# A change to a kernel

A Trainium2 kernel in raw Bass. Each change is traced through the code before it is run; then its result is given, and at the end why.

## The inputs

From the reference program:

~~~python
D_MODEL = 1024
BATCH = 1
SEQ = 512
DEPTH = 2
DEC_BATCH = 8
DEC_SEQ = 8
PAST_LEN = 4096
PAGE_SIZE = 128
D_PLE = 256
D_FF = 2816
D_HALF = D_MODEL // 2
H_A = 4
DK_A = D_HALF // H_A
DV_A = D_HALF // H_A
H_B = 4
DK_B = D_HALF // 2 // H_B
DV_B = D_HALF // H_B
GLA_RANK = 16
GLA_GATE_NORM = 16.0
H_C = 4
DK_C = D_MODEL // H_C
DV_C = 2 * D_MODEL // H_C
ROPE_THETA = 10000.0
CHUNK = 64
EPS = 1e-6
N_AB_LAYERS = (DEPTH + 1) // 2
N_RET_LAYERS = DEPTH // 2
AB_SIZES = (H_A * DK_A, H_A * DK_A, H_A * DV_A, H_A * DV_A,
            H_B * DK_B, H_B * DK_B, H_B * DV_B, GLA_RANK, H_B * DV_B)
RET_SIZES = (H_C * DK_C, H_C * DK_C, H_C * DV_C, H_C * DV_C)
kernel_name = "hgrn2_gla_retnet_macaron_step"
F32 = jnp.float32
_drawn_inputs = setup_inputs
def setup_inputs(seed: int = 0) -> dict:
    key = jax.random.key(seed)
    ks = iter(jax.random.split(key, 40))
    def nrm(shape, scale):
        return jax.random.normal(next(ks), shape, F32) * scale
    def gain(shape):
        return 1.0 + nrm(shape, 0.02)
    d_ab_in = sum(AB_SIZES)
    d_ret_in = sum(RET_SIZES)
    return {
        "x_prompt": nrm((BATCH, SEQ, D_MODEL), 1.0),
        "x_sample": nrm((DEC_BATCH, DEC_SEQ, D_MODEL), 1.0),
        "state_hgrn": nrm((N_AB_LAYERS, DEC_BATCH, H_A, DK_A, DV_A), 0.5),
        "state_gla": nrm((N_AB_LAYERS, DEC_BATCH, H_B, DK_B, DV_B), 0.5),
        "state_ret": nrm((N_RET_LAYERS, DEC_BATCH, H_C, DK_C, DV_C), 0.5),
        "p_prompt": nrm((DEPTH, BATCH, SEQ, D_PLE), 1.0),
        "p_sample": nrm((DEPTH, DEC_BATCH, DEC_SEQ, D_PLE), 1.0),
        "norm_ffn1": gain((DEPTH, D_MODEL)),
        "ffn1_w_in": nrm((DEPTH, D_MODEL, 2 * D_FF), D_MODEL ** -0.5),
        "ffn1_w_out": nrm((DEPTH, D_FF, D_MODEL), D_FF ** -0.5),
        "norm_mix": gain((DEPTH, D_MODEL)),
        "ab_w_in": nrm((N_AB_LAYERS, D_MODEL, d_ab_in), D_MODEL ** -0.5),
        "ab_w_gk2": nrm((N_AB_LAYERS, GLA_RANK, H_B * DK_B), GLA_RANK ** -0.5),
        "ab_b_gk": nrm((N_AB_LAYERS, H_B * DK_B), 0.1),
        "hgrn_lb_logits": nrm((N_AB_LAYERS + 1, H_A * DK_A), 0.5),
        "ab_gn_hgrn": gain((N_AB_LAYERS, DV_A)),
        "ab_gn_gla": gain((N_AB_LAYERS, DV_B)),
        "ab_w_out": nrm((N_AB_LAYERS, H_A * DV_A + H_B * DV_B, D_MODEL), D_MODEL ** -0.5),
        "ret_w_in": nrm((N_RET_LAYERS, D_MODEL, d_ret_in), D_MODEL ** -0.5),
        "ret_gn": gain((N_RET_LAYERS, DV_C)),
        "ret_w_out": nrm((N_RET_LAYERS, H_C * DV_C, D_MODEL), (H_C * DV_C) ** -0.5),
        "norm_ffn2": gain((DEPTH, D_MODEL)),
        "ffn2_w_in": nrm((DEPTH, D_MODEL, 2 * D_FF), D_MODEL ** -0.5),
        "ffn2_w_out": nrm((DEPTH, D_FF, D_MODEL), D_FF ** -0.5),
        "norm_ple": gain((DEPTH, D_MODEL)),
        "ple_w_gate": nrm((DEPTH, D_MODEL, D_MODEL), D_MODEL ** -0.5),
        "ple_w_proj": nrm((DEPTH, D_PLE, D_MODEL), D_PLE ** -0.5),
        "norm_final": gain((D_MODEL,)),
    }
def setup_inputs(seed=0):
    import zlib
    import numpy as np
    out = dict(_drawn_inputs(seed))
    spreads = {}
    factors = {'norm_ffn1': 3.616,
     'ab_gn_hgrn': 20.274,
     'ab_gn_gla': 20.114,
     'ret_gn': 61.032,
     'norm_ffn2': 5.853,
     'norm_ple': 64.0,
     'norm_final': 9.657}
    for name, (base, spread) in spreads.items():
        noise = np.random.default_rng([zlib.crc32(name.encode()), seed]).standard_normal(out[name].shape)
        drawn = base * np.exp(spread * noise) if base else spread * noise
        out[name] = __import__('jax').numpy.asarray(drawn.astype(out[name].dtype))
    for name, factor in factors.items():
        out[name] = (out[name] * factor).astype(out[name].dtype)
    return out
~~~

## The kernel

This version passes the check below. Parts that the changes do not touch are left out, as marked.

~~~python
import numpy as np
import concourse.bass as bass
import concourse.mybir as mybir
F32 = mybir.dt.float32
F32R = mybir.dt.float32r
I32 = mybir.dt.int32
ALU = mybir.AluOpType
ACT = mybir.ActivationFunctionType
P = 128
D = 1024
NB = D // P
TP, TS = 512, 64
T = TP + TS
TH = T // 2
NBAT, LS = 8, 8
DFF = 2816
FF_PARTS = (8, 8, 6)
H = 4
# ... lines 19 to 30 left out
class Lin:
# ... lines 32 to 37 left out
    def div(self, d):
        assert self.k % d == 0
        return Lin(self.c // d, self.k // d, self.i, self.start)
    def mod(self, d):
        assert self.k % d == 0
        return self.c % d
# ... lines 44 to 49 left out
def count(name, n):
    n = n if isinstance(n, Lin) else Lin(n)
    assert n.lowest() >= 0 and (not n.k or n.lowest() > 0 or name in FROM_ONE), name
    return (n + 1 if name in FROM_ONE else n).value()
def two(ap):
    return ap.rearrange("p (a b) -> p a b", a=2)
def build(nc, d, out):
# ... lines 57 to 69 left out
    rinv = sb("rinv", [T])
    rms = sb("rms", [T])
# ... lines 72 to 80 left out
    bgk = small[:, 6:8]
# ... lines 82 to 102 left out
    z1 = sb("z1", [T])
    s1 = sb("s1", [T])
    s2 = sb("s2", [T])
# ... lines 106 to 113 left out
    go = sb("go", [T])
    decay = sb("decay", [2, T])
# ... lines 116 to 119 left out
    S0 = sb("S0", [NBAT, P])
    Sn = sb("Sn", [NBAT, P])
# ... lines 122 to 127 stand in the diff
    gk2 = sq[0:16, 0, 0:2 * P]
    at[0] = free
# ... lines 130 to 132 left out
    kdm = sb("kdm", [NBAT, 2 * P], where=free)
# ... lines 134 to 157 left out
    ps = nc.alloc_psum_tensor("ps", [P, 8, 512], F32)
    sems = {}
    def S(name):
        if name not in sems:
            sems[name] = nc.alloc_semaphore(name)
        return sems[name]
# ... lines 164 to 167 left out
    phases, n, u, g, norm, ffj, ffu = [], 0, 0, 0, 0, 0, 0
# ... lines 169 to 186 left out
    def ready_k(eng, ns, u, i):
        u = u + -2
        if ns == 1:
            eng.wait_ge(S("k_ready"), count("k_ready", Lin(1, 1, i, 1)))
        else:
            eng.wait_ge(S(f"taken{u.mod(2)}"), count(f"taken{u.mod(2)}", u.div(2) + 1))
    def ready_q(eng, ns, u, i):
# ... lines 194 to 196 left out
        else:
            eng.wait_ge(S(f"taken{(u + 1).mod(2)}"), count(f"taken{(u + 1).mod(2)}", (u + 1).div(2) + 1))
# ... lines 199 to 230 left out
    def _(pe):
# ... lines 232 to 242 left out
        def unit(n, u, rhs, K, w0=0, before=None, between=None, ks=None):
            pe.wait_ge(S("lo_made"), count("lo_made", n + 1))
            s = u.mod(2)
            pe.wait_ge(S(f"taken{s}"), count(f"taken{s}", u.div(2)))
# ... lines 247 to 274 left out
        def gated_group(ns, n, u, i, pair, previous_norm, following=True):
            G = lambda name, k: group_count(name, ns, i, pair, k)
            rows = [slice(0, P)] if ns == 1 else [slice(0, 64), slice(64, P)]
            def scores(lev):
                if lev == 0:
                    ready_k(pe, ns, u, i)
                    ready_q(pe, ns, u, i)
                    ka, qa = gk[:, :], gq[:, :]
                else:
                    pe.wait_ge(S("qu"), count("qu", G("qu", lev)))
                    ka, qa = gk[:, :], qu[:, lev % 2, :]
                    if lev > 1:
                        pe.wait_ge(S("kl"), count("kl", G("kl", lev - 1)))
                        ka = kl[:, lev % 2, :]
                for s in range(ns):
                    j = lev * ns + s
                    bank = 4 + j % 2
                    if j >= 2:
                        pe.wait_ge(S("picked"), count("picked", G("picked", j - 1)))
                    else:
                        pe.wait_ge(S("orms"), count("orms", G("orms", 0)))
                    for c in range(CH):
                        t = slice(c * P, (c + 1) * P)
                        last = nc.tensor.matmul(ps[:, bank, t], lhsT=ka[rows[s], t], rhs=qa[rows[s], t],
                                                start=True, stop=True)
                    if lev <= 3:
                        t = slice(TP, T)
                        o = 256 * s + 64 * lev
                        if j:
                            pe.wait_ge(S("picked"), count("picked", G("picked", j)))
                        last = nc.tensor.matmul(ps[0:TS, 6, o:o + TS], lhsT=ka[rows[s], t], rhs=qa[rows[s], t],
                                                start=True, stop=True)
                    last.then_inc(S("scores"), 1)
# ... lines 308 to 321 left out
            def turn_v(s, uv, prompt):
                if prompt:
                    pe.wait_ge(S(f"taken{uv.mod(2)}"), count(f"taken{uv.mod(2)}", uv.div(2) + 1))
                turn_tiles(vf, prompt)
# ... lines 326 to 370 left out
            if ns == 1:
                between = {
# ... lines 373 to 379 left out
            else:
                between = {
# ... lines 382 to 412 left out
        def retention_head(n, u, i, before_last=False, last_head=False):
            R = lambda k, per: Lin(k, per, i)
            def turn_k(kk):
                pe.wait_ge(S("rturned_out"), count("rturned_out", R(kk, 6)))
                if kk == 0:
                    pe.wait_ge(S("rot_k0"), count("rot_k0", R(1, 1)))
                    pe.wait_ge(S("rot_k1"), count("rot_k1", R(1, 1)))
                for c in range(CH):
                    nc.tensor.transpose(ps[:, 7, c * P:(c + 1) * P], rk[:, kk, c * P:(c + 1) * P], ident[:, :])
                nc.tensor.transpose(ps[0:TS, 6, 0:P], rk[:, kk, TP:T], ident[:, :]).then_inc(S("rturned"), 1)
            def turn_v(vb):
                pe.wait_ge(S(f"taken{(u + vb).mod(2)}"), count(f"taken{(u + vb).mod(2)}", (u + vb).div(2) + 1))
                pe.wait_ge(S("rturned_out"), count("rturned_out", R(2 + vb, 6)))
                for c in range(CH):
                    nc.tensor.transpose(ps[:, 7, c * P:(c + 1) * P], rv[:, vb % 2, c * P:(c + 1) * P], ident[:, :])
                nc.tensor.transpose(ps[0:TS, 6, 0:P], rv[:, vb % 2, TP:T], ident[:, :]).then_inc(S("rturned"), 1)
            def scores(j):
                if j >= 2 and j < 4:
                    pe.wait_ge(S("ratt"), count("ratt", R(j - 1, 5)))
                if j == 4:
                    pe.wait_ge(S("rturned_out"), count("rturned_out", R(6, 6)))
                for kk in range(2):
                    if j < 4:
                        last = nc.tensor.matmul(ps[:, 4 + j % 2, 0:TP - P * j], lhsT=rk[:, kk, P * j:P * j + P],
                                                rhs=rq[:, kk, P * j:TP], start=(kk == 0), stop=(kk == 1))
                    else:
                        last = nc.tensor.matmul(ps[0:TS, 6, 0:TS], lhsT=rk[:, kk, TP:T], rhs=rq[:, kk, TP:T],
                                                start=(kk == 0), stop=(kk == 1))
                last.then_inc(S("rscores"), 1)
# ... lines 442 to 452 left out
            def prompt_state(kk):
                pe.wait_ge(S("ro_out"), count("ro_out", R(3 + kk, 5)))
# ... lines 455 to 465 left out
            def sequence(b, kk):
                if kk == 0:
                    pe.wait_ge(S(f"rS0_in{b % 4}"), count(f"rS0_in{b % 4}", Lin(16 * (b // 4 + 1), 32, i)))
# ... lines 469 to 474 left out
                    if b == NBAT - 1:
                        last.then_inc(S("ro_done"), 1)
                j = 2 * b + kk
                if j == 8:
                    pe.wait_ge(S("rstate_out"), count("rstate_out", R(2, 2)))
                elif j:
                    pe.wait_ge(S("rnew"), count("rnew", R(j if j < 8 else j - 1, 16)))
                bank = 5 if b >= 4 and kk == 0 else 7
                nc.tensor.matmul(ps[:, bank, :], lhsT=kdm[0:TS, b, kk * P:(kk + 1) * P],
                                 rhs=rvt[0:TS, CH, :], start=True, stop=True).then_inc(S("rkv"), 1)
            def mean():
                pe.wait_ge(S("rsummed"), count("rsummed", R(3, 3)))
                pe.wait_ge(S("rnew"), count("rnew", R(16, 16)))
                for a in range(2):
                    last = nc.tensor.matmul(ps[:, 4 + a, 0:TH], lhsT=ones[:, :], rhs=sqsum[:, a * TH:(a + 1) * TH],
                                            start=True, stop=True)
                last.then_inc(S("rmean"), 1)
            def variance():
                pe.wait_ge(S("rcent"), count("rcent", R(4, 4)))
                pe.wait_ge(S("rsqsum"), count("rsqsum", R(3, 3)))
                for a in range(2):
                    last = nc.tensor.matmul(ps[:, 4 + a, 0:TH], lhsT=ones[:, :], rhs=sqsum[:, a * TH:(a + 1) * TH],
# ... lines 497 to 506 stand in the diff
                (5, 2): [lambda: sequence(1, 0)], (5, 3): [lambda: sequence(1, 1), lambda: outputs(3)],
                (6, 0): [lambda: sequence(2, 0), lambda: prompt_state(0)], (6, 1): [lambda: sequence(2, 1)],
                (6, 2): [lambda: sequence(3, 0), lambda: prompt_state(1)], (6, 3): [lambda: sequence(3, 1)],
                (7, 0): [lambda: sequence(4, 0), lambda: sequence(4, 1)],
# ... lines 511 to 520 stand in the diff
                        step()
                return run
# ... lines 523 to 529 stand in the diff
        def projection(n, u, ready=None, between={}):
            for m in range(NB):
                wait = lambda k: pe.wait_ge(S("rmixl"), count("rmixl", ready(k)))
                if m == 0 and ready is None:
                    pe.wait_ge(S("rmixl"), count("rmixl", 4 * (H - 1)))
# ... lines 535 to 543 stand in the diff
        pe.wait_ge(S("ones"), count("ones", 1))
        for ph_ in phases:
# ... lines 546 to 552 stand in the diff
                    with pe.Fori(0 if part else 1, J // 2) as i:
                        for k in range(4):
# ... lines 555 to 560 left out
            elif ph_["kind"] == "ab":
                pe.wait_ge(S("ident_in"), count("ident_in", 16))
                first_unit(norm, n, u)
                unit(n + 1, u + 1, xin, NB)
                pe.wait_ge(S(f"taken{u.mod(2)}"), count(f"taken{u.mod(2)}", u.div(2) + 1))
                pe.wait_ge(S("gk2_in"), count("gk2_in", 16))
                for p in range(2):
                    for a in range(2):
                        last = nc.tensor.matmul(ps[:, 4 + 2 * p + a, 0:TH], lhsT=gk2[:, p * P:(p + 1) * P],
                                                rhs=lr[0:16, a * TH:(a + 1) * TH], start=True, stop=True)
                last.then_inc(S("gkz"), 1)
                unit(n + 2, u + 2, xin, NB)
                pe.wait_ge(S("gkz_out"), count("gkz_out", 2))
# ... lines 574 to 603 left out
    def _(act):
        def split(n, used):
# ... lines 606 to 610 left out
            nc.scalar.activation(wh[:, n.mod(2), :], raw[:, r, :], ACT.Copy).then_inc(S("hi_made"), 1)
# ... lines 612 to 627 left out
        def gated_group(ns, n, u, i, pair, previous, following):
# ... lines 629 to 638 left out
            def step(k):
                split(n + (k + 2), u + (k + 1))
            def taken(k):
                act.wait_ge(S(f"taken{(u + k).mod(2)}"), count(f"taken{(u + k).mod(2)}", (u + k).div(2) + 1))
# ... lines 643 to 649 left out
            def gate_sigmoid(s):
                taken(ns + s)
                if s:
                    act.wait_ge(S("gate"), count("gate", G("gate", s)))
# ... lines 654 to 663 stand in the diff
                turn_out(vt[:, 1], True)
                turn_out(vt[:, 1], False)
                heads_high(*previous)
                step(2)
                gate_sigmoid(0)
                step(3)
# ... lines 670 to 673 left out
            if following:
                step(2 * ns)
            turn_out(klt, False)
            if following == "hgrn":
                taken(2 * ns)
# ... lines 679 to 684 left out
            if following:
                step(2 * ns + 1)
            if following == "hgrn":
# ... lines 688 to 693 stand in the diff
        def query_sigmoid():
            nc.scalar.activation(gq[:, :], qz[:, :], ACT.Sigmoid).then_inc(S("sig"), 1)
        def head_root(ns, i, pair, s):
            G = lambda name, k: group_count(name, ns, i, pair, k)
            act.wait_ge(S("oss"), count("oss", G("oss", s + 1)))
            nc.scalar.activation(two(hsq[max(s, 0)]), ps[:, 4:6, 0:TH], ACT.Sqrt, bias=eps, scale=1.0 / P)\
# ... lines 700 to 707 left out
        def retention_head(n, u, i, before_last=False, last_head=False):
            R = lambda k, per: Lin(k, per, i)
            o = 8 if last_head else 12
            def step(k):
                split(n + (k + 2), u + (k + 1 if k < o else o + 2 * (k - o + 1)))
            def turned_v(vb):
                act.wait_ge(S("rturned"), count("rturned", R(3 + vb, 6)))
                nc.scalar.activation(rvt[:, 0:CH, vb * P:(vb + 1) * P],
                                     ps[:, 7, :].rearrange("p (c k) -> p c k", c=CH), ACT.Copy)
                nc.scalar.activation(rvt[0:TS, CH, vb * P:(vb + 1) * P], ps[0:TS, 6, 0:P], ACT.Copy)\
                    .then_inc(S("rturned_out"), 1)
            def silu(gb):
                act.wait_ge(S(f"taken{(u + 4 + gb).mod(2)}"),
                            count(f"taken{(u + 4 + gb).mod(2)}", (u + 4 + gb).div(2) + 1))
                nc.scalar.activation(rg[:, gb, :], rv[:, gb % 2, :], ACT.Silu).then_inc(S("rgate"), 1)
            def output(vb):
                act.wait_ge(S("ro_done"), count("ro_done", R(vb + 1, 5)))
# ... lines 725 to 738 stand in the diff
            turned_v(3)
            output(1)
            step(4)
# ... lines 742 to 744 left out
            step(5)
            silu(1)
            for kk in range(2):
                act.wait_ge(S("rstate"), count("rstate", R(kk + 1, 2)))
                nc.scalar.activation(rSt[:, kk, :], ps[:, 4 + kk, :], ACT.Copy).then_inc(S("rstate_out"), 1)
            step(6)
            silu(2)
            step(7)
            silu(3)
# ... lines 754 to 768 stand in the diff
            if last_head:
                step(10)
                step(11)
# ... lines 772 to 774 left out
            if not last_head:
                step(10)
                step(11)
                for k in range(12, 12 if before_last else 16):
                    step(k)
        act.wait_ge(S("small_in"), count("small_in", 32))
        act.wait_ge(S("lb_shift"), count("lb_shift", 1))
        nc.scalar.activation(lbe, lbe, ACT.Exp).then_inc(S("lb_exp"), 1)
# ... lines 783 to 787 left out
        for ph_ in phases:
            n, u, norm = Lin(ph_["n"]), Lin(ph_["u"]), ph_["norm"]
            norm_root(norm)
            def x_new(k):
                act.wait_ge(S(f"taken{(u + k).mod(2)}"), count(f"taken{(u + k).mod(2)}", (u + k).div(2) + 1))
            if ph_["kind"] == "ffn":
                j0 = ph_["j"]
                for part, J in enumerate(FF_PARTS):
                    with act.Fori(0, J // 2) as i:
                        for k in range(2):
# ... lines 798 to 800 left out
                            act.wait_ge(S(f"taken{uu.mod(2)}"), count(f"taken{uu.mod(2)}", uu.div(2) + 1))
                            act.wait_ge(S("gated"), count("gated", j))
                            nc.scalar.activation(fs[:, k, :], fa[:, k, :], ACT.Silu).then_inc(S("silu"), 1)
                            split(nn + 3, uu + 2)
                            act.wait_ge(S("gated"), count("gated", j + 1))
# ... lines 806 to 811 left out
                            norm_prep(norm + 1, m, lambda: x_new(m))
                    n, u = n + NB, u + NB
# ... lines 814 to 830 stand in the diff
                query_sigmoid()
                n, u = n + 3, u + 3
# ... lines 833 to 848 left out
            elif ph_["kind"] == "ret":
# ... lines 850 to 857 left out
                for m in range(NB):
                    if m % 2 == 1:
                        split(n + (14 + m // 2), u + (-NB + m + 1))
                    norm_prep(norm + 1, m, lambda: act.wait_ge(S(f"taken{(u + (-NB + m)).mod(2)}"), count(f"taken{(u + (-NB + m)).mod(2)}", (u + (-NB + m)).div(2) + 1)))
            else:
# ... lines 863 to 866 left out
                for m in range(NB):
                    split(n + (m + 2), u + (m + 1))
                    act.wait_ge(S(f"taken{(u + m).mod(2)}"), count(f"taken{(u + m).mod(2)}", (u + m).div(2) + 1))
# ... lines 870 to 877 left out
    def _(dve):
# ... lines 879 to 887 left out
        def scaled(dst, u):
            dve.wait_ge(S("unit"), count("unit", u + 1))
            nc.vector.tensor_tensor(two(dst), pair_of(u), two(rinv[:, :]), ALU.mult).then_inc(S(f"taken{u.mod(2)}"), 1)
        def add_to_x(m, u, scale):
            dve.wait_ge(S("unit"), count("unit", u + 1))
            nc.vector.scalar_tensor_tensor(out=two(x[:, m, :]), in0=pair_of(u), scalar=scale, in1=two(x[:, m, :]),
                                           op0=ALU.mult, op1=ALU.add).then_inc(S(f"taken{u.mod(2)}"), 1)
        def norm_low(norm, m):
# ... lines 896 to 898 left out
            nc.vector.scalar_tensor_tensor(out=xl[:, m, :], in0=x[:, m, :], scalar=gains[:, norm, m:m + 1],
                                           in1=xh[:, m, :], op0=ALU.mult, op1=ALU.subtract).then_inc(S("xl_made"), 1)
# ... lines 901 to 904 left out
        def gated_group(ns, n, u, i, pair, previous, following):
            G = lambda name, k: group_count(name, ns, i, pair, k)
            U = gU[:, :] if ns == 1 else decay[:, pair, :]
            def picked(lev):
                for s in range(ns):
# ... lines 910 to 912 left out
                    dve.wait_ge(S("scores"), reached)
# ... lines 914 to 930 left out
            def level(lev):
                h = 1 << (lev - 1)
                R = T if h <= 4 else TP
                if lev > 2:
                    dve.wait_ge(S("scores"), count("scores", G("scores", (lev - 1) * ns)))
# ... lines 936 to 947 left out
            def invert(quarter):
                if previous:
                    root_inverse(*previous, quarter)
            def gate_scaled(s):
                scaled(gate[:, s, :], u + (ns + s))
            def gated(s):
                dve.wait_ge(S("sig"), count("sig", G("sig", 4 if ns == 1 else s + 1)))
                nc.vector.tensor_tensor(gate[:, s, :], gate[:, s, :], s1[:, :], ALU.mult).then_inc(S("gate"), 1)
            level(1)
            level(2)
            invert(0)
            picked(0)
# ... lines 960 to 966 stand in the diff
            level(4)
            if ns == 2:
# ... lines 969 to 971 left out
                invert(3)
                picked(3)
                level(5)
                heads_output(*previous)
                split(n + 4)
                gate_scaled(0)
                gated(0)
# ... lines 979 to 984 left out
                gated(1)
            else:
                picked(3)
                invert(3)
# ... lines 989 to 994 stand in the diff
                gate_scaled(0)
                picked(5)
                level(7)
                gated(0)
            picked(6)
            dve.wait_ge(S("scores"), count("scores", G("scores", 7 * ns)))
# ... lines 1001 to 1023 left out
            Tb = U[:, TP:T].rearrange("p (b t) -> p b t", t=LS)[:, :, LS - 1:LS].broadcast_to([P, NBAT, P])
# ... lines 1025 to 1032 left out
            if following:
# ... lines 1034 to 1037 left out
                else:
                    dve.wait_ge(S("unit"), count("unit", u + (2 * ns + 2)))
# ... lines 1040 to 1045 stand in the diff
            nc.vector.tensor_scalar(gU[:, :], s1[:, :], one_lb_at(h), lb_at(h), ALU.mult, ALU.add)
            nc.vector.tensor_scalar(gk[:, :], s2[:, :], one_lb_at(h), None, ALU.mult).then_inc(S("k_ready"), 1)
# ... lines 1048 to 1050 left out
        def root_inverse(ns, i, pair, s, quarter):
            r = quarter * ns // 4
            q = s - ns + 1 + r
            w = ns * T // 4
            o = quarter * w - r * T
# ... lines 1056 to 1070 left out
        def queries_keys(n, u, R, norm_steps=None):
            tail = norm_steps or [lambda: None] * 3
            def rotate(dst, second, first, k):
                dve.wait_ge(S(f"taken{(u + k).mod(2)}"), count(f"taken{(u + k).mod(2)}", (u + k).div(2) + 1))
# ... lines 1075 to 1077 left out
                nc.vector.tensor_tensor(dst[:, 0, :], dst[:, 0, :], rtd[:, :], ALU.subtract).then_inc(S(second), 1)
# ... lines 1079 to 1093 left out
        def retention_head(n, u, i, before_last=False, last_head=False):
# ... lines 1095 to 1104 left out
            def sequence(b):
                for kk in range(2):
                    bank = 5 if b >= 4 and kk == 0 else 7
                    dve.wait_ge(S("rkv"), count("rkv", R(2 * b + kk + 1, 16)))
# ... lines 1109 to 1134 left out
            def centred():
                dve.wait_ge(S("rmean"), count("rmean", R(1, 1)))
                for vb in range(4):
                    nc.vector.scalar_tensor_tensor(out=two(ro[:, vb, :]), in0=ps[:, 4:6, 0:TH], scalar=-1.0 / 512,
                                                   in1=two(ro[:, vb, :]), op0=ALU.mult, op1=ALU.add)\
                        .then_inc(S("rcent"), 1)
            def gated(then=lambda vb: None):
                dve.wait_ge(S("rgate"), count("rgate", R(4, 4)))
                for vb in range(4):
                    dve.wait_ge(S("rsq"), count("rsq", R(vb + 1, 4)))
                    nc.vector.scalar_tensor_tensor(out=ro[:, vb, :], in0=ro[:, vb, :], scalar=gnormR[:, vb:vb + 1],
                                                   in1=rg[:, vb, :], op0=ALU.mult, op1=ALU.mult)\
                        .then_inc(S("rnorm"), 1)
                dve.wait_ge(S("rrms"), count("rrms", R(1, 1)))
                nc.vector.reciprocal(rr, rr).then_inc(S("rrr"), 1)
                dve.wait_ge(S("rrr"), count("rrr", R(1, 1)))
                for vb in range(4):
                    dve.wait_ge(S("rnorm"), count("rnorm", R(vb + 1, 4)))
                    nc.vector.tensor_tensor(ro[:, vb, :], ro[:, vb, :], rr, ALU.mult).then_inc(S("rmix"), 1)
                for vb in range(4):
                    then(vb)
            if last_head:
                def projected(m):
                    if m % 2 == 1:
# ... lines 1159 to 1168 stand in the diff
                return
            for m in range(NB):
# ... lines 1171 to 1177 left out
        nc.vector.tensor_tensor(lbe[:, 0:4], logits[:, 0:4], lbmax, ALU.subtract)
        nc.vector.tensor_tensor(lbe[:, 4:8], logits[:, 4:8], lbmax, ALU.subtract).then_inc(S("lb_shift"), 1)
# ... lines 1180 to 1200 left out
        for ph_ in phases:
            n, u, norm = Lin(ph_["n"]), Lin(ph_["u"]), ph_["norm"]
            norm_inverse(norm)
            if ph_["kind"] == "ffn":
                j0 = ph_["j"]
                for part, J in enumerate(FF_PARTS):
                    with dve.Fori(0, J // 2) as i:
                        for k in range(2):
# ... lines 1209 to 1216 left out
                            dve.wait_ge(S(f"taken{(uu + 1).mod(2)}"), count(f"taken{(uu + 1).mod(2)}", (uu + 1).div(2) + 1))
                            dve.wait_ge(S("hid_low"), count("hid_low", j))
                            nc.vector.tensor_tensor(ff[:, k, :], fs[:, k, :], fb[:, k, :], ALU.mult)\
                                .then_inc(S("gated"), 1)
# ... lines 1221 to 1228 left out
            elif ph_["kind"] == "ab":
# ... lines 1230 to 1233 left out
                nc.vector.tensor_tensor(two(lr[0:16, :]), ps[0:16, 2 * u.mod(2):2 * u.mod(2) + 2, 0:TH],
                                        two(rinv[0:16, :]), ALU.mult).then_inc(S(f"taken{u.mod(2)}"), 1)
                split(n + 3)
# ... lines 1237 to 1249 stand in the diff
                queries_ready(0, 0)
                n, u = n + 3, u + 3
# ... lines 1252 to 1261 left out
                for quarter in range(4):
                    root_inverse(2, None, 1, 1, quarter)
# ... lines 1264 to 1271 left out
            elif ph_["kind"] == "ret":
# ... lines 1273 to 1286 left out
            else:
# ... lines 1288 to 1299 left out
                for m in range(NB):
# ... lines 1301 to 1305 left out
                    nc.vector.tensor_tensor(two(pt[:, m % 2, :]), pair_of(u + m), two(pg[:, m, :]), ALU.mult)\
                        .then_inc(S(f"taken{(u + m).mod(2)}"), 1)
                    dve.wait_ge(S(f"taken{(u + m).mod(2)}"), count(f"taken{(u + m).mod(2)}", (u + m).div(2) + 1))
# ... lines 1309 to 1318 left out
    def _(pool):
# ... lines 1320 to 1330 left out
        def gated_group(ns, u, i, pair, previous):
# ... lines 1332 to 1346 left out
            if ns == 2:
                pool.wait_ge(S("decay"), count("decay", 2))
            for lev in range(1, NLEV + 1):
# ... lines 1350 to 1352 left out
                if lev > 1:
                    if lev > 3:
                        pool.wait_ge(S("scores"), count("scores", G("scores", (lev - 1) * ns)))
# ... lines 1356 to 1375 left out
            pool.wait_ge(S("scores"), count("scores", G("scores", 7 * ns)))
# ... lines 1377 to 1387 left out
        def heads_low(ns, i, pair, s):
            G = lambda name, k: group_count(name, ns, i, pair, k)
            for r in range(ns):
# ... lines 1391 to 1396 left out
                nc.gpsimd.tensor_tensor(lo, hout[r], hi, ALU.subtract).then_inc(S("omixl"), 1)
# ... lines 1398 to 1400 left out
        def rotate(u, R, dst, k, a, done):
            for c in (k - 1, k):
                pool.wait_ge(S(f"taken{(u + c).mod(2)}"), count(f"taken{(u + c).mod(2)}", (u + c).div(2) + 1))
# ... lines 1404 to 1407 left out
        def retention_head(u, i, before_last=False, last_head=False):
# ... lines 1409 to 1417 left out
            nc.gpsimd.tensor_tensor(kdm[0:TS, :, :], kd[0:TS, CH, :].unsqueeze(1).broadcast_to([TS, NBAT, 2 * P]),
                                    batch_of[0:TS, :].unsqueeze(2).broadcast_to([TS, NBAT, 2 * P]), ALU.mult)\
                .then_inc(S("kdm"), 1)
            def reload(b):
                reached = early(pool, count(f"rS_out{b % 4}", Lin(16 * (b // 4 + 1), 32, i)))
                pool.wait_ge(S("ones"), 1)
                pool.wait_ge(S(f"rS_out{b % 4}"), reached)
                pool.dma_start(rS0[:, b % 4, :, :], d["s_ret"][(Lin(b + 4, NBAT, i)).value()])\
                    .then_inc(S(f"rS0_in{b % 4}"), 16)
# ... lines 1427 to 1431 left out
            for b in range(NBAT):
                reached = early(pool, count("rnew", R(2 * b + 2, 16)))
                pool.wait_ge(S("ones"), 1)
# ... lines 1435 to 1447 stand in the diff
                    nc.gpsimd.tensor_tensor(rsum, sq[:, 0, :], sq[:, 1, :], ALU.add).then_inc(S("rsqsum"), 1)
# ... lines 1449 to 1451 left out
            if not last_head:
                rotate(u + 8, lambda k, per: R(k + per, per), rq, 1, 1, "rot_q1")
            for vb in range(4):
                pool.wait_ge(S("rmixh"), count("rmixh", R(vb + 1, 4)))
                nc.gpsimd.tensor_tensor(hid[1][:, vb, :], ro[:, vb, :], hid[0][:, vb, :], ALU.subtract)\
                    .then_inc(S("rmixl"), 1)
            if not last_head:
# ... lines 1459 to 1461 left out
        for ph_ in phases:
            norm = ph_["norm"]
            if ph_["kind"] == "ffn":
                j0 = ph_["j"]
                for J in FF_PARTS:
                    with pool.Fori(0, J // 2) as i:
                        for k in range(2):
                            pool.wait_ge(S("hid_high"), count("hid_high", Lin(j0 + k + 1, 2, i)))
                            nc.gpsimd.tensor_tensor(hid[1][:, i * 2 + k, :], ff[:, k, :], hid[0][:, i * 2 + k, :], ALU.subtract)\
# ... lines 1471 to 1485 left out
            elif ph_["kind"] == "ret":
# ... lines 1487 to 1489 left out
                for b in range(4):
                    pool.dma_start(rS0[:, b, :, :], d["s_ret"][b]).then_inc(S(f"rS0_in{b}"), 16)
# ... lines 1492 to 1497 left out
                    retention_head(Lin(ph_["u"] + 4, 12 + NB, i), i)
# ... lines 1499 to 1505 stand in the diff
                pool.dma_start(praw[:, :, :], d["pT"][ph_["layer"]]).then_inc(S("praw_in"), 16)
            norm_total(norm + 1)
    block_cm.__exit__(None, None, None)
def _tiles(w, k0, k1, c0):
    return w[k0 * P:k1 * P, c0:c0 + P].reshape(k1 - k0, P, P).transpose(1, 0, 2).reshape(P, -1)
def _weight_stream(a):
    w = np.zeros((N_PIECES, P, D), np.float32)
# ... lines 1513 to 1569 left out
def _constants():
# ... lines 1571 to 1580 left out
    for h in range(H):
# ... lines 1582 to 1585 left out
        ctab[h, 0:TS, TP:TP + TS] = np.where((s // LS == t // LS) & (t >= s), np.exp(lg * (t - s)) / 16, 0)
        ctab[h, :, TP + TS:TP + 2 * TS] = np.exp(lg * (np.arange(TS) % LS + 1))[None, :]
        o = TP + 2 * TS
        for c in range(CH):
            ctab[h, :, o + c] = np.exp(lg * (TP - 1 - (c * P + np.arange(P)))) / 16
        ctab[h, 0:TS, o + CH] = np.exp(lg * (LS - 1 - np.arange(TS) % LS)) / 16
        ctab[h, :, o + CH + 1] = np.exp(lg * LS)
    return {"masks": masks, "cosT": np.cos(ang).astype(np.float32), "sinT": np.sin(ang).astype(np.float32),
            "ctab": ctab, "ident": np.eye(P, dtype=np.float32)}
def kernel(**inputs):
    from concourse import bacc
    from concourse.bass_utils import run_bass_kernel_spmd
    a = {k: np.asarray(v) for k, v in inputs.items()}
    gains = np.zeros((P, 9, NB), np.float32)
# ... lines 1600 to 1603 left out
    small = np.zeros((P, 24), np.float32)
    small[:, 0:1] = _columns(a["ab_gn_hgrn"][0])
    small[:, 1:2] = _columns(a["ab_gn_gla"][0])
    small[:, 2:6] = _columns(a["ret_gn"][0])
    small[:, 6:8] = _columns(a["ab_b_gk"][0])
# ... lines 1609 to 1616 stand in the diff
        "xT": _feature_major(a["x_prompt"], a["x_sample"], D),
        "pT": np.stack([_feature_major(a["p_prompt"][k], a["p_sample"][k], 2 * P).transpose(1, 0, 2) for k in range(2)]),
        "s_hgrn": a["state_hgrn"][0].transpose(1, 2, 0, 3), "s_gla": s_gla, "s_ret": s_ret,
        "gains": gains, "small": small, "gk2": a["ab_w_gk2"][0], **_constants(),
    }
    arrays = {k: np.ascontiguousarray(v) for k, v in arrays.items()}
# ... lines 1623 to 1625 left out
    shapes = {"yT": (NB, P, T), "hgrn_p": (H, P, P), "gla_p": (2, P, P), "ret_p": (H, P, 2, 4 * P),
              "hgrn_s": (H, P, NBAT, P), "gla_s": (2, P, NBAT, P), "ret_s": (H * NBAT, P, 2, 4 * P)}
# ... lines 1628 to 1630 left out
    r = {k: np.asarray(r[f"out_{k}"]) for k in shapes}
    y = r["yT"].reshape(D, T).T
    c = np.ascontiguousarray
    return (c(y[:TP]).reshape(1, TP, D), c(y[TP:]).reshape(NBAT, LS, D),
            r["hgrn_p"].reshape(1, 1, H, P, P), r["gla_p"].reshape(1, 1, H, 64, P),
            c(r["ret_p"].transpose(0, 2, 1, 3)).reshape(1, 1, H, 2 * P, 4 * P),
            c(r["hgrn_s"].transpose(2, 0, 1, 3)).reshape(1, NBAT, H, P, P),
            c(r["gla_s"].reshape(2, 2, 64, NBAT, P).transpose(3, 0, 1, 2, 4)).reshape(1, NBAT, H, 64, P),
            c(r["ret_s"].reshape(H, NBAT, P, 2, 4 * P).transpose(1, 0, 3, 2, 4)).reshape(1, NBAT, H, 2 * P, 4 * P))
~~~

## The check

Each version is built for the chip and then run in the instruction-level simulator with its race detector on. The run must end, and the outputs must be finite and agree with the reference within bounds. A version can fail by a data race, a semaphore race, a deadlock, NaN or inf, wrong values, a read of memory that it has not written, or a refusal by the build. The simulator fills memory that was never written with NaN and refuses most reads of bytes that still belong to an earlier tile. The race detector takes semaphore waits and drains, with what follows from them, as order. Queue order serves between TensorE's matmuls and transposes, except in the row-tile case below; on another engine it does not order a compute instruction's write after an earlier compute instruction's read, whatever the distance. It also counts as data races, when nothing orders them, two engines on one PSUM bank and 32-partition quadrant, reads included; two matmuls from different row tiles of one tiling mode into one bank and quadrant; and two Pool instructions in which different Q7 cores both read or both write the same 16 partitions, the cores being counted from each operand's start partition. A wait on an engine's compute instruction covers its earlier compute instructions. Most reads of SBUF or PSUM bytes last written under another tensor's name are refused, padding included.

## Change 1, to the kernel above

~~~diff
--- before.py
+++ after.py
@@ -122,6 +122,7 @@
     vm = sb("vm", [2, NBAT, P])
     masks = sb("masks", [NLEV, P], I32)
     lr = go
+    gkz = [z1[:, :], go[:, :]]
     kz, qz = rms, sqsum
     hout = [go[:, :], qz[:, :]]
     hsq = [sq[:, 1, :], kz[:, :]]
@@ -497,10 +498,10 @@
                                             start=True, stop=True)
                 last.then_inc(S("rvar"), 1)
             between = {
-                (0, 0): [lambda: turn_k(0)], (0, 1): [lambda: scores(0)], (0, 2): [lambda: turn_k(1)],
-                (1, 0): [lambda: scores(1)], (1, 1): [lambda: turn_v(0)],
-                (2, 0): [lambda: scores(2)], (2, 1): [lambda: turn_v(1)],
-                (3, 0): [lambda: scores(3)], (3, 1): [lambda: turn_v(2)],
+                (0, 2): [lambda: turn_k(0)], (0, 3): [lambda: scores(0)], (1, 0): [lambda: turn_k(1)],
+                (1, 1): [lambda: scores(1)], (1, 3): [lambda: turn_v(0)],
+                (2, 0): [lambda: scores(2)], (2, 2): [lambda: turn_v(1)],
+                (3, 0): [lambda: scores(3)], (3, 2): [lambda: turn_v(2)],
                 (4, 0): [lambda: outputs(0)], (4, 1): [lambda: turn_v(3)], (4, 2): [lambda: outputs(1)],
                 (4, 3): [lambda: scores(4)],
                 (5, 0): [own_tokens, lambda: sequence(0, 0)], (5, 1): [lambda: sequence(0, 1), lambda: outputs(2)],
@@ -511,10 +512,8 @@
                 (7, 1): [lambda: sequence(5, 0), lambda: sequence(5, 1)],
                 (7, 2): [lambda: sequence(6, 0), lambda: sequence(6, 1)],
                 (7, 3): [lambda: sequence(7, 0), lambda: sequence(7, 1)],
-                (8, 3): [mean], (10, 0): [variance],
+                (9, 0): [mean], (10, 1): [variance],
             }
-            if last_head:
-                between[(7, 3)].append(mean)
             def put_in(k):
                 def run(q):
                     for step in between.get((k, q), ()):
@@ -523,7 +522,7 @@
             for k in range(8 if last_head else 12):
                 unit(n + k, u + k, xin, NB, between=put_in(k))
             if last_head:
-                projection(n + 8, u + 8, between={3: variance})
+                projection(n + 8, u + 8, between={1: mean, 4: variance})
                 projection(n + 12, u + (8 + NB), ready=lambda k: Lin(4 * (H - 1) + k + 1))
             elif not before_last:
                 projection(n + 12, u + 12, ready=lambda k: R(k + 1, 4))
@@ -535,9 +534,9 @@
                 unit(n + m // 2, u + m, hin, 4, w0=4 * (m % 2), before=wait if m == 0 and ready else None)
                 if m in between:
                     between[m]()
-        def first_unit(norm, n, u):
+        def first_unit(norm, n, u, quarter=2):
             def between(q):
-                if q == (2 if norm else 3):
+                if q == quarter:
                     norm_sum(norm)
             unit(n, u, xin, NB, before=lambda k: pe.wait_ge(S("xl_made"), count("xl_made", NB * norm + k + 1)),
                  between=between)
@@ -546,7 +545,7 @@
             n, u, norm = Lin(ph_["n"]), Lin(ph_["u"]), ph_["norm"]
             if ph_["kind"] == "ffn":
                 j0 = ph_["j"]
-                first_unit(norm, n, u)
+                first_unit(norm, n, u, quarter=3 if norm in (0, 4) else 2)
                 for k in range(1, 4):
                     unit(n + k, u + k, xin, NB)
                 for part, J in enumerate(FF_PARTS):
@@ -654,10 +653,17 @@
                 nc.scalar.activation(s1[:, :], gate[:, s, :], ACT.Sigmoid).then_inc(S("sig"), 1)
             if previous:
                 head_root(*previous)
+            else:
+                decay_log(0)
             step(0)
+            if not previous:
+                decay_exp(0)
             turn_out(vt[:, 0], True)
             turn_out(vt[:, 0], False)
-            if ns == 1 and previous:
+            if not previous:
+                decay_log(1)
+                decay_exp(1)
+            elif ns == 1:
                 heads_high(*previous)
             step(1)
             if ns == 2:
@@ -688,6 +694,19 @@
                 taken(2 * ns + 1)
                 act.wait_ge(S("qu"), count("qu", G("qu", 8)))
                 query_sigmoid()
+        def decay_log(p):
+            act.wait_ge(S("k_ready"), count("k_ready", 1))
+            if p:
+                act.wait_ge(S("gk_min"), count("gk_min", 1))
+            act.wait_ge(S("gkz_out"), count("gkz_out", p + 1))
+            nc.scalar.activation(s1[:, :], gkz[p], ACT.Abs).then_inc(S("gk_ln"), 1)
+            act.wait_ge(S("gk_ln"), count("gk_ln", 3 * p + 1))
+            nc.scalar.activation(s2[:, :], s1[:, :], ACT.Exp, scale=-1.0).then_inc(S("gk_ln"), 1)
+            act.wait_ge(S("gk_ln"), count("gk_ln", 3 * p + 2))
+            nc.scalar.activation(s1[:, :], s2[:, :], ACT.Ln, bias=1.0).then_inc(S("gk_ln"), 1)
+        def decay_exp(p):
+            act.wait_ge(S("gk_min"), count("gk_min", p + 1))
+            nc.scalar.activation(decay[:, p, :], gkz[p], ACT.Exp, scale=1.0 / 16).then_inc(S("decay"), 1)
         def key_sigmoids():
             nc.scalar.activation(s1[:, :], kz[:, :], ACT.Sigmoid).then_inc(S("sig"), 1)
             nc.scalar.activation(s2[:, :], kz[:, :], ACT.Sigmoid, scale=-1.0).then_inc(S("sig"), 1)
@@ -725,14 +744,17 @@
                 nc.scalar.activation(ro[:, vb, 0:TP], ps[:, 4 + vb % 2, :], ACT.Copy).then_inc(S("ro_out"), 1)
             act.wait_ge(S("ctab_in"), count("ctab_in", R(16, 16)))
             for kk in range(2):
+                if kk:
+                    step(0)
                 act.wait_ge(S("rturned"), count("rturned", R(1 + kk, 6)))
                 for c in range(CH):
                     nc.scalar.activation(kd[:, c, kk * P:(kk + 1) * P], ps[:, 7, c * P:(c + 1) * P], ACT.Copy,
                                          scale=kdec[:, c:c + 1])
                 nc.scalar.activation(kd[0:TS, CH, kk * P:(kk + 1) * P], ps[0:TS, 6, 0:P], ACT.Copy, scale=kdecs)\
                     .then_inc(S("rturned_out"), 1)
-            step(0)
-            for k in range(1, 4):
+            step(1)
+            turned_v(0)
+            for k in range(2, 4):
                 turned_v(k - 1)
                 step(k)
             output(0)
@@ -754,15 +776,12 @@
             act.wait_ge(S("ro_done"), count("ro_done", R(5, 5)))
             nc.scalar.activation(ro[:, :, TP:T], ps[:, 6, 0:4 * TS].rearrange("p (v t) -> p v t", v=4), ACT.Copy)\
                 .then_inc(S("ro_out"), 1)
-            if not last_head:
-                step(8)
+            step(8)
             for vb in range(4):
                 act.wait_ge(S("rcent"), count("rcent", R(vb + 1, 4)))
                 if vb >= 2:
                     act.wait_ge(S("rsqsum"), count("rsqsum", R(vb - 1, 3)))
                 nc.scalar.activation(sq[:, vb % 2, :], ro[:, vb, :], ACT.Square).then_inc(S("rsq"), 1)
-            if last_head:
-                step(8)
             step(9)
             act.wait_ge(S("rvar"), count("rvar", R(1, 1)))
             nc.scalar.activation(two(rr), ps[:, 4:6, 0:TH], ACT.Sqrt, bias=eps, scale=1.0 / 512).then_inc(S("rrms"), 1)
@@ -814,17 +833,7 @@
             elif ph_["kind"] == "ab":
                 split(n + 2, u + 1)
                 split(n + 3, u + 2)
-                for p in range(2):
-                    act.wait_ge(S("gkz_out"), count("gkz_out", p + 1))
-                    if p:
-                        act.wait_ge(S("gk_min"), count("gk_min", 1))
-                    nc.scalar.activation(s1[:, :], z1[:, :], ACT.Abs).then_inc(S("gk_ln"), 1)
-                    act.wait_ge(S("gk_ln"), count("gk_ln", 3 * p + 1))
-                    nc.scalar.activation(s2[:, :], s1[:, :], ACT.Exp, scale=-1.0).then_inc(S("gk_ln"), 1)
-                    act.wait_ge(S("gk_ln"), count("gk_ln", 3 * p + 2))
-                    nc.scalar.activation(s1[:, :], s2[:, :], ACT.Ln, bias=1.0).then_inc(S("gk_ln"), 1)
-                    act.wait_ge(S("gk_min"), count("gk_min", p + 1))
-                    nc.scalar.activation(decay[:, p, :], z1[:, :], ACT.Exp, scale=1.0 / 16).then_inc(S("decay"), 1)
+                act.wait_ge(S(f"taken{(u + 1).mod(2)}"), count(f"taken{(u + 1).mod(2)}", (u + 1).div(2) + 1))
                 key_sigmoids()
                 split(n + 4, u + 3)
                 act.wait_ge(S(f"taken{(u + 2).mod(2)}"), count(f"taken{(u + 2).mod(2)}", (u + 2).div(2) + 1))
@@ -960,7 +969,10 @@
             split(n + 2)
             scaled(vf[:, :], u)
             picked(1)
-            invert(1)
+            if previous:
+                invert(1)
+            else:
+                decay_min(0)
             level(3)
             picked(2)
             invert(2)
@@ -989,6 +1001,8 @@
                 level(5)
                 if previous:
                     heads_output(*previous)
+                else:
+                    decay_min(1)
                 picked(4)
                 level(6)
                 split(n + 3)
@@ -1040,6 +1054,10 @@
                     nc.vector.scalar_tensor_tensor(out=two(gq[:, :]), in0=pair_of(u + (2 * ns + 1)), scalar=0.125,
                                                    in1=two(rinv[:, :]), op0=ALU.mult, op1=ALU.mult)\
                         .then_inc(S(f"taken{(u + (2 * ns + 1)).mod(2)}"), 1)
+        def decay_min(p):
+            dve.wait_ge(S("gk_ln"), count("gk_ln", 3 * p + 3))
+            nc.vector.scalar_tensor_tensor(out=gkz[p], in0=gkz[p], scalar=0.0, in1=s1[:, :],
+                                           op0=ALU.min, op1=ALU.subtract).then_inc(S("gk_min"), 1)
         def keys_ready(i, ahead):
             h = i + ahead
             dve.wait_ge(S("sig"), count("sig", group_count("sig", 1, i, None, 4 * ahead + 2)))
@@ -1159,10 +1177,12 @@
                         split(n + (10 + m // 2))
                     add_to_x(m, u + (8 + m), 1.0)
                 summed()
+                projected(0)
+                projected(1)
                 centred()
-                for m in range(4):
+                for m in range(2, 5):
                     projected(m)
-                gated(lambda vb: projected(4 + vb))
+                gated(lambda vb: projected(5 + vb) if vb < 3 else None)
                 return
             queries_keys(n + 8, u + 8, lambda k, per: R(k + per, per), [summed, centred, gated])
             if before_last:
@@ -1237,13 +1257,8 @@
                 scaled(kz[:, :], u + 1)
                 dve.wait_ge(S("gkz"), count("gkz", 1))
                 for p in range(2):
-                    if p:
-                        dve.wait_ge(S("decay"), count("decay", 1))
-                    nc.vector.tensor_scalar(two(z1[:, :]), ps[:, 4 + 2 * p:6 + 2 * p, 0:TH], bgk[:, p:p + 1], None,
+                    nc.vector.tensor_scalar(two(gkz[p]), ps[:, 4 + 2 * p:6 + 2 * p, 0:TH], bgk[:, p:p + 1], None,
                                             ALU.add).then_inc(S("gkz_out"), 1)
-                    dve.wait_ge(S("gk_ln"), count("gk_ln", 3 * p + 3))
-                    nc.vector.scalar_tensor_tensor(out=z1[:, :], in0=z1[:, :], scalar=0.0, in1=s1[:, :],
-                                                   op0=ALU.min, op1=ALU.subtract).then_inc(S("gk_min"), 1)
                 keys_ready(0, 0)
                 split(n + 4)
                 scaled(qz[:, :], u + 2)
@@ -1435,13 +1450,13 @@
                 pool.wait_ge(S("rnew"), reached)
                 pool.dma_start(out["ret_s"][Lin(b, NBAT, i).value()], rS0[:, b % 4, :, :])\
                     .then_inc(S(f"rS_out{b % 4}"), 16)
-                if b:
+                if b and (b <= 4 or not last_head):
                     reload(b - 1)
                 if b == 3:
                     store_prompt()
             if not last_head:
                 load_tables(i + 1)
-            reload(NBAT - 1)
+                reload(NBAT - 1)
             for vb in range(1, 4):
                 pool.wait_ge(S("rsq"), count("rsq", R(vb + 1, 4)))
                 if vb == 1:
@@ -1499,7 +1514,7 @@
                 retention_head(u0 + (4 + (H - 2) * (12 + NB)), H - 2, before_last=True)
                 retention_head(u0 + (4 + (H - 1) * (12 + NB) - NB), H - 1, last_head=True)
                 for b in range(4):
-                    pool.wait_ge(S(f"rS0_in{b}"), count(f"rS0_in{b}", 16 * (2 * H + 1)))
+                    pool.wait_ge(S(f"rS0_in{b}"), count(f"rS0_in{b}", 16 * 2 * H))
                     pool.wait_ge(S(f"rS_out{b}"), count(f"rS_out{b}", 32 * H))
             else:
                 pool.wait_ge(S("hid_low"), count("hid_low", ph_["j"]))
@@ -1609,8 +1624,7 @@
     small[:, 8:12] = _columns(a["hgrn_lb_logits"][0])
     small[:, 12:16] = _columns(a["hgrn_lb_logits"][1])
     small[0:TS, 16:24] = np.arange(TS)[:, None] // LS == np.arange(NBAT)[None, :]
-    s_ret = np.zeros((H * NBAT + 4, P, 2, 4 * P), np.float32)
-    s_ret[:H * NBAT] = a["state_ret"][0].transpose(1, 0, 2, 3).reshape(H * NBAT, 2, P, 4 * P).transpose(0, 2, 1, 3)
+    s_ret = a["state_ret"][0].transpose(1, 0, 2, 3).reshape(H * NBAT, 2, P, 4 * P).transpose(0, 2, 1, 3)
     s_gla = a["state_gla"][0].reshape(NBAT, 2, 2, 64, P).transpose(1, 2, 3, 0, 4).reshape(2, P, NBAT, P)
     arrays = {
         "w": _weight_stream(a),
~~~

### Trace

1. The hunks, in order.
   - `gkz = [z1[:, :], go[:, :]]` is added; `lr` and `hout[0]` also live in `go`.
   - PE retention `between`: `turn_k`, `scores` and `turn_v` move by quarters (banks 4 to 7), `mean` goes to (9, 0) and `variance` to (10, 1).
   - The last head's `mean` and `variance` go into the projection at m = 1 and m = 4.
   - `first_unit` takes a quarter.
   - ACT and DVE: the decay work (`gk_ln`, `gk_min`, `decay`; `s1`, `s2`) moves into the first gated group.
   - ACT retention: `step(0)`, `step(1)` and `step(8)` move.
   - DVE last head: the `projected` calls are regrouped.
   - Pool: the last head drops four reloads, and the final wait becomes `16 * 2 * H`.
   - Host: `s_ret` loses four zero rows.

2. `go` as `gkz[1]`. PE reads `lr` (`go[0:16]`) in the four gk2 matmuls, and the last does `then_inc(S("gkz"), 1)`. DVE waits `gkz` 1 before it writes `z1` from banks 4-5 and `go` from banks 6-7. Both are full 128-partition writes, one PSUM input each, which is legal for VectorE. PE reuses banks 4-7 only after `gkz_out` 2. The write of `go` over `lr` is ordered.

3. `s1` and `s2`. `key_sigmoids` writes them, and DVE reads both in `keys_ready`, whose last instruction increments `k_ready`. `decay_log(0)` waits `k_ready` 1, so overwriting is safe. Then Abs gives `gk_ln` 1, Exp 2 and Ln 3, each awaited. `decay_min(0)` waits 3, updates `z1` and sets `gk_min` 1. `decay_log(1)` waits `gk_min` 1 before Abs rewrites `s1`, and counts 4, 5, 6. `decay_min(1)` waits 6. `decay_exp(1)` waits `gk_min` 2, so `gate_sigmoid(0)`, later on ACT, writes `s1` after DVE's read.
   The old `gk_min` wait also ordered `key_sigmoids` behind `scaled(kz[:, :], u + 1)`. The new wait on `taken` of u + 1 replaces it exactly.

4. Does the first group deadlock? ACT: `decay_log(0)`, `step(0)`, `decay_exp(0)`, two `turn_out`, `decay_log(1)`, `decay_exp(1)`, `step(1)`. DVE: levels 1 and 2, `picked(0)`, `split(n + 2)`, `scaled(vf)`, `picked(1)`, `decay_min(0)`, and so on to level 5, `decay_min(1)`, `picked(4)`, level 6, `split(n + 3)`.
   - `split(n + 2)` needs `step(0)`, which precedes `decay_exp(0)`.
   - `decay_min(0)` needs `decay_log(0)`, at the very start of ACT's list.
   - `decay_exp(1)` holds back `step(1)`, and hence DVE's `split(n + 3)`, which comes after `decay_min(1)`. PE's unit n + 2 needs only `lo_made` n + 3, given by `split(n + 2)`.
   - In the later ns == 1 groups `heads_high(*previous)` stands at the same ACT place and waits for `heads_output` at the same DVE place, with the same PE placement. PE therefore reaches `scores(3)` without `step(1)`.
   No cycle closes.

5. Who reads `decay`, and when is `go` reused? Pool waits `decay` 2 for ns == 2. DVE lost its `decay` 1 wait, but `gated(0)` waits `sig` 4 in the first group. That counts `gate_sigmoid(0)`, which follows `decay_exp(1)` on ACT, and a wait on an engine's compute instruction covers its earlier compute instructions. Later DVE reads of `decay` and head writes of `go` are thus ordered. Any use of `z1`, `s1`, `s2` and `go` inside `level` and `picked` would be on lines left out.

6. Retention start.
   - Unit 0 now holds `turn_k(0)` and `scores(0)`; ACT copies kd 0, then `step(0)` waits for unit 0.
   - Unit 1 holds `turn_k(1)` (`rturned_out` 1), `scores(1)` and `turn_v(0)` (`rturned_out` 2). ACT copies kd 1 after `step(0)`, which does not need unit 1. Unit 1 then ends and `step(1)` passes.
   - `turn_v(1)` in unit 2 waits `rturned_out` 3 from `turned_v(0)`, after `step(1)`, satisfied already by unit 1. `turn_v(2)` in unit 3 waits 4 from `turned_v(1)`, ahead of `step(2)`. `turn_v(3)` waits 5 from `turned_v(2)`, ahead of `step(3)`; unit 4 needs only `step(2)`.
   Banks 6 and 7 are rewritten only after `rturned_out`. `scores` still follows `turn_k(0)` with its two rotation waits, so `rk` is ready.

7. Middle heads: `mean` at (9, 0) waits `rsummed` 3 and `rnew` 16. Formerly PE could not go on past unit 8 without DVE's `summed`; the demand is now later. Of PE's units, `step(8)` needs only unit 8. `centred` needs unit 9 under way, that is DVE's split of n + 9 and `taken` of u + 7. Most of that DVE order is left out; what prints (`queries_keys(n + 8, ...)` taking the tail steps) puts the earlier splits ahead. `variance` at (10, 1) is in the same unit as before.

8. Last head by hand, o = 8. ACT `step(8)` is `split(n + 10, u + 10)`, so it waits for m = 1. DVE: `projected(0)`, `projected(1)` with `split(n + 10)`, then `centred`. PE: m = 0, m = 1, `mean`; `mean` needs `rsummed`, done before. ACT squares follow `rcent`. `step(9)` uses u + 12, the end of m = 3; m = 3 needs `taken` of u + 9, from `projected(1)`. `projected(3)` splits n + 11. m = 4 uses n + 10, then `variance` waits `rcent` 4 and `rsqsum` 3. `gated` waits `rrms`, which follows `step(9)`. Then `projected` of 5, 6, 7 uses `step(10)` (u + 14, m = 5) and `step(11)` (u + 16, m = 7). All eight m are covered, with splits in order. `mean` overwrites banks 4 and 5 behind the same waits as before, and `variance` behind DVE's read through `rcent`.

9. Reload counts. Each slot of `rS0` gets 1 initial load, 2 in each of three heads, and 1 in the last: 8 = 2H, so 128. The largest wait in `sequence` (i = 3, b >= 4) is 32 + 96 = 128, which is met. `reload(0)` to `reload(3)` of the last head read rows 28 to 31. Head 2 reads at most 7 + 4 + 16 = 27. With 32 rows nothing is out of bounds. `rS_out` still ends at 32H.

10. `first_unit` only shifts `norm_sum` by a quarter inside a unit; at norm 0 it is 3 as before, and at norm 4 it is later. The ab phase keeps 2. At quarter 3 the unit does not need the sum to end.

11. The riskiest new access is `gkz[1]` in `go`, live from the gk2 evacuation into the first group. It is closed in front by the `gkz` wait and behind by `gated(0)` on `sig` 4. The cycle feared at `decay_exp(1)` closes by the matching `heads_high` position. Remaining doubt lies in unprinted uses of `z1`, `s1` and `s2`, and in DVE's order in `queries_keys`. The forecast is a pass.

Verdict before the run: it passes the check (chance of passing: 82 in 100).

### Result

The version passed the check.

## Why change 1 passed

A near version failed with a data race:

~~~text
RaceCondition: Single-core race (core 0)
READ(rms_56) without proper synchronization with prior op WRITE(rms_56) which is Activation instruction #149, but this READ is only synchronized with Activation instructions through #148.
Prior Instruction I-15080 : ACT Activation wait:S[rinv]>=1 out=[dt.float32@rms_56_set:[[576, 128], [1, 576]]] in=[dt.float32@ps_set+2048:[[4096, 128], [512, 2], [1, 288]], dt.float32@small_62_set+48:[[64, 128], [1, 1]], 0.0009765625, 0] func=ActivationFunctionType.Sqrt  update:S[rms]++1
[cut]
~~~

From that version to this one:

~~~diff
--- before.py
+++ after.py
@@ -834,4 +834,5 @@
                 split(n + 2, u + 1)
                 split(n + 3, u + 2)
+                act.wait_ge(S(f"taken{(u + 1).mod(2)}"), count(f"taken{(u + 1).mod(2)}", (u + 1).div(2) + 1))
                 key_sigmoids()
                 split(n + 4, u + 3)
~~~

It could most easily have broken at `key_sigmoids()` in the gate phase. `kz` is `rms`, so its first line reads the buffer that DVE fills by `scaled(kz[:, :], u + 1)`.

In the passing kernel the removed loop stood in front. Its first wait, `gkz_out` at 1, and then its `gk_min` waits, are met by DVE instructions that follow that `scaled` call, so they covered it. The change moves the loop into `decay_log` and `decay_exp`, after `key_sigmoids()`. The wait on `taken` of u + 1, the semaphore which `scaled` itself increments, takes over.

The near version differs by that line alone. Its message names a read of `rms_56` that nothing orders after ACT's own Sqrt into `rms` (scale 0.0009765625, 1/1024, the norm root). The reader is cut; it is likely the first Sigmoid of `key_sigmoids`, whose last preceding write was then that Sqrt, because DVE's write had not been waited for. With the wait, ACT is ordered behind DVE's overwrite.

The rule is in the message: a read needs synchronisation with the prior write; and, if the reader is that Sigmoid, even from its own engine. The Trainium skill's page "VectorE: DVE Perf Modes" likewise says that AWS's compiler treats a same-engine read-after-write as needing a semaphore. What the chip would read without the wait was not run.

The trace in hindsight. The forecast was right, and step 3 decided it: it found that the removed block also ordered `key_sigmoids` behind `scaled(kz[:, :], u + 1)` and that the new `taken` wait replaces that. Step 11 ranked `gkz[1]` as riskier, though the near version broke at `kz`.

Step 4 has a false phrase: "needs only `lo_made` n + 3". `unit` also waits `taken` of the unit two before, here u, given by `scaled(vf[:, :], u)`, which DVE issues before `decay_min(0)`; the conclusion stands. In step 6, "unit 4 needs only `step(2)`" holds among ACT's steps alone: `unit` also waits there for `lo_made` n + 5 and for `taken` of u + 2.

Steps 6 and 8 take `split`'s wait from a body left out, and step 7 leans on unseen DVE order. The pass settles, in the simulator, the doubts about unseen uses of `z1`, `s1` and `s2` and the order in `queries_keys`.

To carry over. When a block of waits moves past an instruction on the same engine, list what those waits also ordered for that instruction, above all where its operand is an alias such as `kz` for `rms`.
